# Moving the down-projection weight loads of the expert loop from the scalar queue to the sync queue, and rescheduling the bias-row prefetch and the wait for the expert order

A Trainium2 kernel in raw Bass, reviewed for correctness before it was run.

## The reference

~~~python
import jax
import jax.numpy as jnp
from jax import lax
import numpy as np
D_MODEL = 1024
BATCH = 1
SEQ = 512
DEPTH = 1
GLA_HEADS = 4
GLA_DK = D_MODEL // 8
GLA_DV = D_MODEL // 4
GLA_GATE_RANK = 16
GLA_TAU = 16.0
GLA_CHUNK = 64
GLA_K_WIDTH = GLA_HEADS * GLA_DK
GLA_V_WIDTH = GLA_HEADS * GLA_DV
ATT_GROUPS = ((128, 1), (512, 4), (2048, 16))
ATT_HEADS_PER_GROUP = 8
ATT_HEAD_DIM = 64
ATT_BLOCK = 128
ROT_DIM = ATT_HEAD_DIM // 4
ROPE_THETA = 500000.0
ATT_QKV_WIDTH = len(ATT_GROUPS) * ATT_HEADS_PER_GROUP * ATT_HEAD_DIM
ATT_OUT_WIDTH = ATT_HEADS_PER_GROUP * ATT_HEAD_DIM
IN_SPLIT_SIZES = (GLA_K_WIDTH, GLA_K_WIDTH, GLA_V_WIDTH, GLA_V_WIDTH, GLA_GATE_RANK,
                  ATT_QKV_WIDTH, ATT_QKV_WIDTH, ATT_QKV_WIDTH, D_MODEL, D_MODEL)
IN_WIDTH = sum(IN_SPLIT_SIZES)
N_EXPERTS = 32
TOP_K = 4
EXPERT_FF = D_MODEL
SWIGLU_LIMIT = 7.0
SWIGLU_ALPHA = 1.702
MOE_BLOCK = 128
EPS = 1e-5
kernel_name = 'hybrid_gla_dilated_attn_moe'
def rmsnorm(x, g):
    xf = x.astype(jnp.float32)
    y = xf * lax.rsqrt(jnp.mean(xf * xf, axis=-1, keepdims=True) + EPS)
    return (y * g.astype(jnp.float32)).astype(x.dtype)
def partial_rotary(t, pos):
    half = ROT_DIM // 2
    inv_freq = ROPE_THETA ** (-jnp.arange(half, dtype=jnp.float32) * (2.0 / ROT_DIM))
    ang = pos[:, None] * inv_freq[None, :]
    cos = jnp.cos(ang)[None, :, None, :]
    sin = jnp.sin(ang)[None, :, None, :]
    tf = t.astype(jnp.float32)
    r1 = tf[..., :half]
    r2 = tf[..., half:ROT_DIM]
    out = jnp.concatenate([r1 * cos - r2 * sin, r2 * cos + r1 * sin, tf[..., ROT_DIM:]], axis=-1)
    return out.astype(t.dtype)
def gla_chunked(q, k, v, log_decay):
    B, S, H, dk = q.shape
    C = GLA_CHUNK
    nc = S // C
    def chunks(t):
        return t.astype(jnp.float32).reshape(B, nc, C, H, t.shape[-1]).transpose(0, 3, 1, 2, 4)
    qc = chunks(q) * (dk ** -0.5)
    kc, vc, gc = chunks(k), chunks(v), chunks(log_decay)
    b = jnp.cumsum(gc, axis=3)
    b_last = b[:, :, :, -1:, :]
    qe = qc * jnp.exp(b)
    ke = kc * jnp.exp(-b)
    kd = kc * jnp.exp(b_last - b)
    causal = jnp.tril(jnp.ones((C, C), dtype=bool))
    A = jnp.where(causal, jnp.einsum('bhnid,bhnjd->bhnij', qe, ke), 0.0)
    o_intra = jnp.einsum('bhnij,bhnjv->bhniv', A, vc)
    U = jnp.einsum('bhnjd,bhnjv->bhndv', kd, vc)
    decay = jnp.exp(b_last[:, :, :, 0, :])
    def step(state, inp):
        dec, u = inp
        return dec[..., None] * state + u, state
    state0 = jnp.zeros((B, H, dk, vc.shape[-1]), jnp.float32)
    _, prev = lax.scan(step, state0, (decay.transpose(2, 0, 1, 3), U.transpose(2, 0, 1, 3, 4)))
    prev = prev.transpose(1, 2, 0, 3, 4)
    o_inter = jnp.einsum('bhnid,bhndv->bhniv', qe, prev)
    o = o_intra + o_inter
    return o.transpose(0, 2, 3, 1, 4).reshape(B, S, H, vc.shape[-1])
def dilated_group(q, k, v, window, dilation):
    B, S, H, hd = q.shape
    L = ATT_BLOCK
    steps = window // dilation
    unit = dilation * L
    Sp = -(-S // unit) * unit
    n = Sp // dilation
    nb = n // L
    def to_blocks(t):
        t = jnp.pad(t, ((0, 0), (0, Sp - S), (0, 0), (0, 0)))
        t = t.reshape(B, n, dilation, H, hd).transpose(0, 2, 3, 1, 4)
        return t.reshape(B, dilation, H, nb, L, hd)
    def with_prev(t):
        prev = jnp.concatenate([jnp.zeros_like(t[:, :, :, :1]), t[:, :, :, :-1]], axis=3)
        return jnp.concatenate([prev, t], axis=4)
    qb = to_blocks(q)
    kw = with_prev(to_blocks(k))
    vw = with_prev(to_blocks(v))
    s = jnp.einsum('brhnqe,brhnke->brhnqk', qb, kw, preferred_element_type=jnp.float32) * (hd ** -0.5)
    qi = jnp.arange(L)[:, None]
    ki = jnp.arange(2 * L)[None, :]
    dist = qi + L - ki
    band = (dist >= 0) & (dist <= steps)
    has_prev = (jnp.arange(nb)[:, None, None] > 0) | (ki >= L)[None]
    mask = band[None] & has_prev
    s = jnp.where(mask, s, -jnp.inf)
    mx = jnp.max(s, axis=-1, keepdims=True)
    e = jnp.exp(s - mx)
    den = jnp.sum(e, axis=-1, keepdims=True)
    o = jnp.einsum('brhnqk,brhnke->brhnqe', e / den, vw.astype(jnp.float32))
    lse = (mx + jnp.log(den))[..., 0]
    o = o.reshape(B, dilation, H, n, hd).transpose(0, 3, 1, 2, 4).reshape(B, Sp, H, hd)[:, :S]
    lse = lse.reshape(B, dilation, H, n).transpose(0, 3, 1, 2).reshape(B, Sp, H)[:, :S]
    return o, lse
def hybrid_mixer(xn, w_in, gla_gate_up, gla_gate_bias, gla_norm_g, w_branch_gla, w_branch_att, w_mix_out):
    B, S, D = xn.shape
    proj = xn @ w_in
    points = np.cumsum(IN_SPLIT_SIZES)[:-1].tolist()
    gq, gk, gv, gr, glr, aq, ak, av, gate_gla, gate_att = jnp.split(proj, points, axis=-1)
    log_decay = jax.nn.log_sigmoid((glr @ gla_gate_up + gla_gate_bias).astype(jnp.float32)) / GLA_TAU
    o = gla_chunked(gq.reshape(B, S, GLA_HEADS, GLA_DK), gk.reshape(B, S, GLA_HEADS, GLA_DK),
                    gv.reshape(B, S, GLA_HEADS, GLA_DV), log_decay.reshape(B, S, GLA_HEADS, GLA_DK))
    o = o * lax.rsqrt(jnp.mean(o * o, axis=-1, keepdims=True) + EPS) * gla_norm_g.astype(jnp.float32)
    o = o * jax.nn.silu(gr.reshape(B, S, GLA_HEADS, GLA_DV).astype(jnp.float32))
    y_gla = o.reshape(B, S, GLA_V_WIDTH).astype(xn.dtype)
    n_heads = len(ATT_GROUPS) * ATT_HEADS_PER_GROUP
    pos = jnp.arange(S, dtype=jnp.float32)
    aq = partial_rotary(aq.reshape(B, S, n_heads, ATT_HEAD_DIM), pos)
    ak = partial_rotary(ak.reshape(B, S, n_heads, ATT_HEAD_DIM), pos)
    av = av.reshape(B, S, n_heads, ATT_HEAD_DIM)
    outs, lses = [], []
    for g, (window, dilation) in enumerate(ATT_GROUPS):
        hs = slice(g * ATT_HEADS_PER_GROUP, (g + 1) * ATT_HEADS_PER_GROUP)
        o_g, lse_g = dilated_group(aq[:, :, hs], ak[:, :, hs], av[:, :, hs], window, dilation)
        outs.append(o_g)
        lses.append(lse_g)
    alpha = jax.nn.softmax(jnp.stack(lses), axis=0)
    y_att = jnp.sum(alpha[..., None] * jnp.stack(outs), axis=0)
    y_att = y_att.reshape(B, S, ATT_OUT_WIDTH).astype(xn.dtype)
    merged = (jax.nn.sigmoid(gate_gla) * (y_gla @ w_branch_gla)
              + jax.nn.sigmoid(gate_att) * (y_att @ w_branch_att))
    return merged @ w_mix_out
def moe(xn, router_w, router_b, w_gate_up, b_gate_up, w_down, b_down):
    N, D = xn.shape
    logits = (xn @ router_w + router_b).astype(jnp.float32)
    top_v, top_e = lax.top_k(logits, TOP_K)
    gates = jax.nn.softmax(top_v, axis=-1)
    M = N * TOP_K
    e_flat = top_e.reshape(M)
    g_flat = gates.reshape(M)
    tok = jnp.arange(M, dtype=jnp.int32) // TOP_K
    order = jnp.argsort(e_flat)
    e_s, tok_s, g_s = e_flat[order], tok[order], g_flat[order]
    counts = jnp.bincount(e_flat, length=N_EXPERTS)
    starts = jnp.cumsum(counts) - counts
    padded = (counts + MOE_BLOCK - 1) // MOE_BLOCK * MOE_BLOCK
    pstarts = jnp.cumsum(padded) - padded
    dest = pstarts[e_s] + jnp.arange(M, dtype=jnp.int32) - starts[e_s]
    n_blocks = -(-M // MOE_BLOCK) + N_EXPERTS
    P = n_blocks * MOE_BLOCK
    x_pad = jnp.zeros((P, D), xn.dtype).at[dest].set(xn[tok_s])
    block_end = jnp.cumsum(padded) // MOE_BLOCK
    block_expert = jnp.minimum(jnp.searchsorted(block_end, jnp.arange(n_blocks), side='right'), N_EXPERTS - 1)
    def expert_block(args):
        xb, e = args
        h = xb @ w_gate_up[e] + b_gate_up[e]
        gate = jnp.minimum(h[:, ::2], SWIGLU_LIMIT)
        up = jnp.clip(h[:, 1::2], -SWIGLU_LIMIT, SWIGLU_LIMIT)
        act = (up + 1.0) * (gate * jax.nn.sigmoid(SWIGLU_ALPHA * gate))
        return act @ w_down[e] + b_down[e]
    y_pad = lax.map(expert_block, (x_pad.reshape(n_blocks, MOE_BLOCK, D), block_expert)).reshape(P, D)
    contrib = y_pad[dest] * g_s[:, None].astype(y_pad.dtype)
    return jax.ops.segment_sum(contrib, tok_s, num_segments=N)
def setup_inputs(seed: int = 0) -> dict:
    key = jax.random.key(seed)
    ks = jax.random.split(key, 17)
    def nrm(k, shape, scale):
        return jax.random.normal(k, shape, jnp.float32) * scale
    return {
        'x': nrm(ks[0], (BATCH, SEQ, D_MODEL), 1.0),
        'norm_mix_g': 1.0 + nrm(ks[1], (DEPTH, D_MODEL), 0.02),
        'w_in': nrm(ks[2], (DEPTH, D_MODEL, IN_WIDTH), D_MODEL ** -0.5),
        'gla_gate_up': nrm(ks[3], (DEPTH, GLA_GATE_RANK, GLA_K_WIDTH), GLA_GATE_RANK ** -0.5),
        'gla_gate_bias': nrm(ks[4], (DEPTH, GLA_K_WIDTH), 0.1),
        'gla_norm_g': 1.0 + nrm(ks[5], (DEPTH, GLA_DV), 0.02),
        'w_branch_gla': nrm(ks[6], (DEPTH, GLA_V_WIDTH, D_MODEL), GLA_V_WIDTH ** -0.5),
        'w_branch_att': nrm(ks[7], (DEPTH, ATT_OUT_WIDTH, D_MODEL), ATT_OUT_WIDTH ** -0.5),
        'w_mix_out': nrm(ks[8], (DEPTH, D_MODEL, D_MODEL), D_MODEL ** -0.5),
        'norm_ffn_g': 1.0 + nrm(ks[9], (DEPTH, D_MODEL), 0.02),
        'router_w': nrm(ks[10], (DEPTH, D_MODEL, N_EXPERTS), D_MODEL ** -0.5),
        'router_b': nrm(ks[11], (DEPTH, N_EXPERTS), 0.01),
        'expert_w_gate_up': nrm(ks[12], (DEPTH, N_EXPERTS, D_MODEL, 2 * EXPERT_FF), D_MODEL ** -0.5),
        'expert_b_gate_up': nrm(ks[13], (DEPTH, N_EXPERTS, 2 * EXPERT_FF), 0.01),
        'expert_w_down': nrm(ks[14], (DEPTH, N_EXPERTS, EXPERT_FF, D_MODEL), EXPERT_FF ** -0.5),
        'expert_b_down': nrm(ks[15], (DEPTH, N_EXPERTS, D_MODEL), 0.01),
        'norm_final_g': 1.0 + nrm(ks[16], (D_MODEL,), 0.02),
    }
def reference(x, norm_mix_g, w_in, gla_gate_up, gla_gate_bias, gla_norm_g, w_branch_gla, w_branch_att,
              w_mix_out, norm_ffn_g, router_w, router_b, expert_w_gate_up, expert_b_gate_up,
              expert_w_down, expert_b_down, norm_final_g):
    B, S, D = x.shape
    h = x
    for l in range(DEPTH):
        h = h + hybrid_mixer(rmsnorm(h, norm_mix_g[l]), w_in[l], gla_gate_up[l], gla_gate_bias[l],
                             gla_norm_g[l], w_branch_gla[l], w_branch_att[l], w_mix_out[l])
        hn = rmsnorm(h, norm_ffn_g[l]).reshape(B * S, D)
        h = h + moe(hn, router_w[l], router_b[l], expert_w_gate_up[l], expert_b_gate_up[l],
                    expert_w_down[l], expert_b_down[l]).reshape(B, S, D)
    return rmsnorm(h, norm_final_g)
_drawn_inputs = setup_inputs
def setup_inputs(seed=0):
    import zlib
    import numpy as np
    out = dict(_drawn_inputs(seed))
    spreads = {}
    factors = {'expert_b_gate_up': 8.0, 'expert_b_down': 8.0, 'norm_final_g': 2.859}
    for name, (base, spread) in spreads.items():
        noise = np.random.default_rng([zlib.crc32(name.encode()), seed]).standard_normal(out[name].shape)
        drawn = base * np.exp(spread * noise) if base else spread * noise
        out[name] = jnp.asarray(drawn.astype(out[name].dtype))
    for name, factor in factors.items():
        out[name] = (out[name] * factor).astype(out[name].dtype)
    return out
~~~

## The kernel before

This version passed the check below.

Parts that the change does not touch are left out, as marked.

~~~python
import math
from contextlib import ExitStack, contextmanager
import numpy as np
import concourse.bass as bass
from concourse import mybir
F32 = mybir.dt.float32
F32R = mybir.dt.float32r
I32 = mybir.dt.int32
U32 = mybir.dt.uint32
ALU = mybir.AluOpType
ACT = mybir.ActivationFunctionType
AX = mybir.AxisListType
P = 128
SEQ, D_MODEL = 512, 1024
NB = SEQ // P
KT = D_MODEL // P
HALF_KT = KT // 2
COLS = 512
GLA_HEADS, GLA_DK, GLA_DV, GLA_CHUNK, GLA_RANK = 4, 128, 256, 64, 16
GLA_TAU = 16.0
GLA_K_WIDTH, GLA_V_WIDTH = GLA_HEADS * GLA_DK, GLA_HEADS * GLA_DV
N_CHUNKS = SEQ // GLA_CHUNK
ATT_GROUPS = ((128, 1), (512, 4), (2048, 16))
ATT_HEADS, HEAD_DIM, ROT_DIM, ROPE_THETA = 8, 64, 16, 500000.0
RES = 4
ATT_OUT = ATT_HEADS * HEAD_DIM
ATT_QKV = len(ATT_GROUPS) * ATT_OUT
ATT_KEYS = 2 * P + P + P
QUARTER = P // RES
MASKED = -1.0e30
COL_GQ = 0
COL_GK = COL_GQ + GLA_K_WIDTH
COL_GV = COL_GK + GLA_K_WIDTH
COL_GR = COL_GV + GLA_V_WIDTH
COL_GLR = COL_GR + GLA_V_WIDTH
COL_AQ = COL_GLR + GLA_RANK
COL_AV = COL_AQ + 2 * ATT_QKV
COL_GATE = COL_AV + ATT_QKV
N_EXPERTS, TOP_K, FF = 32, 4, D_MODEL
FIRST_SLOTS = 96
FEW_SLOTS = 64
ORDERED = slice(2, N_EXPERTS - 1)
N_ORDERED = ORDERED.stop - ORDERED.start
GROUPS_AT = tuple((FEW_SLOTS if p in range(ORDERED.start, ORDERED.stop) and (p - ORDERED.start) % 5 in (0, 2) else FIRST_SLOTS) // 32
                  for p in range(N_EXPERTS))
GROUPS_BEFORE = tuple(sum(GROUPS_AT[:p]) for p in range(N_EXPERTS + 1))
N_FEW = sum(n * 32 == FEW_SLOTS for n in GROUPS_AT)
N_MANY = N_ORDERED - N_FEW
# ... lines 49 to 56 left out
MOST_FURTHER = most_further()
SWIGLU_LIMIT, SWIGLU_ALPHA = 7.0, 1.702
EPS = 1e-5
def shape_constants():
# ... lines 61 to 67 left out
    c["rope_T"] = np.stack([np.tile(a[order].T, (ATT_HEADS, 1)) for order in (np.arange(SEQ), by_residue) for a in (cos, sin)],
# ... lines 69 to 98 left out
    for p in range(ORDERED.start, ORDERED.stop):
        if GROUPS_AT[p] * QUARTER == FEW_SLOTS:
            order.append(N_MANY + few)
            few += 1
        else:
            order.append(many)
            many += 1
    numbers = np.stack([np.array(order), np.arange(ORDERED.start, ORDERED.stop)]).astype(np.float32)
# ... lines 107 to 114 left out
CONSTANTS = shape_constants()
# ... lines 116 to 128 left out
class Kernel:
    def __init__(self, nc, t):
        self.nc, self.t, self.groups = nc, t, 0
    def sem(self, name):
        handle = self.nc.alloc_semaphore(name=name)
        if self.stage_sems is not None:
            self.stage_sems.append(handle)
        return handle
    @contextmanager
# ... lines 138 to 144 left out
    def sb(self, stack, name, shape, dt=F32):
        return stack.enter_context(self.nc.sbuf_tensor(name, shape, dt))
    def build(self):
        nc = self.nc
        with ExitStack() as top:
            self.stage_sems = None
            self.psum = top.enter_context(nc.psum_tensor("psum", [P, 8, COLS], F32))
# ... lines 152 to 165 left out
            self.normed = nc.dram_tensor("normed_rows", [SEQ, D_MODEL], F32).ap()
            self.total = nc.dram_tensor("residual_rows", [SEQ, D_MODEL], F32).ap()
            self.table = nc.dram_tensor("slots_of_experts", [(P + 1) * N_EXPERTS, 2], F32).ap()
            self.bias_table = nc.dram_tensor("biases_hi_lo", [N_EXPERTS, 4, 2, COLS], F32).ap()
            self.yg_away = nc.dram_tensor("y_glaT_away", [P, KT * SEQ], F32).ap()
# ... lines 171 to 175 left out
            with ExitStack() as late:
# ... lines 177 to 181 left out
                with ExitStack() as moe:
                    self.bias_split = self.sb(moe, "bias_hi_lo", [P, 2, COLS], F32R)
                    self.bias_rows = [self.sb(moe, f"bias_rows{u}", [P, COLS]) for u in range(2)]
                    self.bias_in = [self.sem(f"bias_rows_in{u}") for u in range(2)]
                    later = [self.sb(moe, f"expert_chunk_late{j}", [P, 2, self.WIDE]) for j in range(self.RING - self.GU)]
                    self.rowsT = self.sb(moe, "rowsT", [P, KT, FIRST_SLOTS])
                    self.actT = self.sb(moe, "activationsT", [P, self.PER_HALF, 2, FIRST_SLOTS])
# ... lines 189 to 191 left out
                    self.sb(moe, "unused", [P, 224])
                    self.chunk_loaded = [self.sem(f"expert_chunk_loaded{j}") for j in range(self.RING)]
                    first = [self.sb(moe, f"expert_chunk{j}", [P, 2, self.WIDE]) for j in range(self.GU)]
                    self.expert_ring = first + [later[j] for j in (0, 2, 6, 1, 3, 7, 4, 5)]
                    self.weight_rows = self.sb(moe, "weights_hi_hi_lo", [P, NB, 3, N_EXPERTS], F32R)
# ... lines 197 to 213 left out
                    self.moe = {n: self.sem("moe_" + n) for n in (
                        "tables_in", "weight_rows", "weights_turned", "used", "gu", "sig", "p", "act", "act_turned", "aT_out",
                        "y_out", "scattered", "hot", "listed", "none", "index", "pieces", "gathered", "x_turned", "x_out",
                        "cleared", "passed", "weights_out", "hot_turned", "hotT", "y_hi", "y_lo", "totals", "table_cleared",
                        "records", "placed", "lists_in", "ordered", "all_pieces", "last_weight", "half_set", "summed", "squared", "means",
                        "powed", "done")}
                    self.residual_stored, self.normed_stored = self.sem("residual_stored"), self.sem("normed_stored")
# ... lines 221 to 282 left out
    def multiply_block(self, pe, c, b, bank, tokens, weights_stay=False, lhs=None):
        x_hi, x_lo = lhs or (self.x_hi, self.x_lo)
        for kk in range(HALF_KT):
            k = HALF_KT * c + kk
# ... lines 287 to 293 left out
            for n, (stationary, moving) in enumerate(passes):
                last = pe.matmul(bank, stationary, moving, start=(k == 0 and n == 0), stop=(k == KT - 1 and n == 2))
        return last
    def w_in_chunk(self, col):
# ... lines 298 to 307 left out
    def run_groups(self, kind, engine, base, n, source=None, tokens=None, weights_stay=False, lhs=None,
                   evacuate=None, next_split=False):
        def step(i, last):
# ... lines 311 to 315 left out
            else:
                split = self.split_hi if kind == "hi" else self.split_lo
                more = next_split or not last
                if more:
                    split(engine, g + 1, 0)
# ... lines 321 to 335 left out
    def gla(self, stack):
        nc, t = self.nc, self.t
        H, L = GLA_HEADS, SEQ
# ... lines 339 to 348 left out
    def gla_stage(self, stack, qk, v, sg, b_sum, mask, kdT, decay):
        nc, t = self.nc, self.t
        H, L = GLA_HEADS, SEQ
        GROUPS_QK, GROUPS_V, GROUPS_R = 2 * GLA_K_WIDTH // COLS, GLA_V_WIDTH // COLS, GLA_V_WIDTH // COLS
# ... lines 353 to 356 left out
        C, STEPS, LAST_UPDATE = GLA_CHUNK, 2 * NB, N_CHUNKS - 1
# ... lines 358 to 397 left out
        S = {n: self.sem("gla_" + n) for n in (
# ... lines 399 to 415 left out
        with nc.Block() as block:
# ... lines 417 to 455 left out
            def _(pe):
# ... lines 457 to 490 left out
                def inside_chunks(d):
# ... lines 492 to 495 left out
                    for j in range(2):
                        if n:
                            pe.matmul(o_of(d, j), at[:, d % 3, j, :], v[:, n, values(2 * pair + j)], start=(j == 0), stop=False)
                        else:
                            for c in range(2):
                                rows = slice(c * C, (c + 1) * C)
                                pe.matmul(o_of(d, j)[rows, :], at[:, d % 3, j, rows], v[:, n, values(2 * pair + j)],
                                          start=(j == 0), stop=(c == 0 and j == 1))
                def from_states(d):
                    n, pair = place(d)
# ... lines 506 to 555 left out
                for k in range(KT):
                    for n, xT in enumerate((self.x_hi, self.x_lo)):
                        last = pe.matmul(self.bank[4], w_lr_split[:, k].rearrange("p g n -> p (g n)"), xT[:, k, :],
                                         start=(k == 0 and n == 0), stop=(k == KT - 1 and n == 1))
                last.then_inc(lr_full, 1)
                self.multiply_group(pe, base_k, None, weights_stay=True)
# ... lines 562 to 682 left out
            def _(dve):
# ... lines 684 to 808 left out
                for d in range(STEPS):
# ... lines 810 to 812 left out
                    if d:
                        mean_squares(d - 1)
                    if more and 2 * place(d + 1)[0] + 1 < LAST_UPDATE:
                        states(d + 1, 1)
                    if d:
# ... lines 818 to 824 left out
    def attention(self, stack):
        G = len(ATT_GROUPS)
# ... lines 827 to 833 left out
    def attention_stage(self, stack, q, k, near, v, mask):
        nc, t = self.nc, self.t
        G, HALF = len(ATT_GROUPS), ROT_DIM // 2
# ... lines 837 to 842 left out
        HEADS, TILES = ATT_HEADS, ATT_KEYS // P
        PAIRS = RES * HEADS // 2
        BUFS, T_BUFS = 4, 4
# ... lines 846 to 854 left out
        MOVES = HEADS
# ... lines 856 to 867 left out
        S = {n: self.sem("att_" + n) for n in ("scores", "max_done", "exp_done", "inverted", "probs_done", "probs_turned",
                                               "probsT", "pv_done", "pair_out")}
        mask_in = [self.sem(f"att_mask_in{i}") for i in range(2)]
        SCALE = HEAD_DIM ** -0.5
# ... lines 872 to 874 left out
        with nc.Block() as block:
# ... lines 876 to 906 left out
            def _(pe):
# ... lines 908 to 940 left out
                def values(j):
# ... lines 942 to 947 left out
                    Q = QUARTER
# ... lines 949 to 1048 left out
            def _(dve):
# ... lines 1050 to 1068 left out
                def mask_and_max(m):
                    r, u = m // HEADS, m % BUFS
                    if m % HEADS == 0 and r >= 2:
                        dve.wait_ge(mask_in[r % 2], 16)
                    dve.wait_ge(S["scores"], m + 1)
# ... lines 1074 to 1111 left out
    def mix_and_route(self, stack):
        nc, t = self.nc, self.t
        GATES, GLA, MIX = 2 * D_MODEL // COLS, D_MODEL // COLS, D_MODEL // COLS
# ... lines 1115 to 1121 left out
        S = {n: self.sem("mix_" + n) for n in ("y_hi", "y_lo", "x_in", "att_gated", "added", "merged_hi", "merged_lo",
# ... lines 1123 to 1156 left out
        R = {n: self.sem("route_" + n) for n in ("in", "bias_in", "bias_hi", "bias_lo", "half_set", "squared", "early", "means",
# ... lines 1158 to 1160 left out
        E_S = self.moe
        bias, raw_bias = self.bias_split, self.expert_ring[7][:, 0, 0:COLS]
        down_bias, raw_down = self.down_bias, self.expert_ring[6][0:3 * E, 0, :]
        COLS_OF = lambda i: slice(i * COLS, (i + 1) * COLS)
        with nc.Block() as block:
            @block.sync
            def _(sp):
# ... lines 1168 to 1199 left out
                sp.dma_start(self.bias_table.rearrange("e m s n -> (e m) s n"), bias[:].bitcast(F32)).then_inc(R["bias_stored"], 16)
                for k in range(6, self.GU):
                    self.load_gate_up(sp, k, 0, k)
                sp.wait_ge(R["bias_stored"], 16)
                sp.wait_ge(R["rows_cleared"], 2)
                for e in range(2):
                    self.load_bias_rows(sp, e, e)
                for b in range(NB):
                    if b == NB - 1:
                        sp.wait_ge(R["halfway"], 1)
                        for q in range(3):
                            self.load_gate_up(sp, self.body_chunk(0, q), 1, q)
                    sp.wait_ge(self.bank_free[b], last_mix + 1)
                    sp.dma_start(self.total[b * P:(b + 1) * P, :], h[:, b, :]).then_inc(self.residual_stored, 16)
# ... lines 1214 to 1216 left out
                for q in range(3, 6):
                    self.load_gate_up(sp, self.body_chunk(0, q), 1, q)
            @block.gpsimd
            def _(pool):
# ... lines 1221 to 1238 left out
            def _(pe):
# ... lines 1240 to 1249 left out
                for c in range(2):
                    pe.wait_ge(self.lo_done[c], base_att + 1)
                    for b in range(NB):
# ... lines 1253 to 1255 left out
                        for k in range(HALF_KT):
                            col = slice(b * P, (b + 1) * P)
                            for n, (w, y) in enumerate(((self.whi, ya_hi), (self.whi, ya_lo), (self.wlo, ya_hi))):
                                last = pe.matmul(bank, w[c][:, k, col], y[:, k, :], start=(k == 0 and n == 0),
                                                 stop=(k == HALF_KT - 1 and n == 2))
                        last.then_inc(self.bank_full[b] if c else att_full[b], 1)
                        if c == 0 and b == NB - 1:
                            pe.wait_ge(att_full[b], 1)
                            pe.sem_inc(self.chunk_used, 1)
# ... lines 1265 to 1286 left out
                def router(n):
                    b, f = divmod(n, 2)
                    pe.wait_ge(R["scaled_w"], 1)
                    pe.wait_ge(R["hT_out"], n + 1)
                    if b >= 2 and f == 0:
                        pe.wait_ge(R["read"], b - 1)
                    for k in range(HALF_KT):
                        last = pe.matmul(self.bank[6 + b % 2][:, 0:E], hT[:, b % 2, HALF_KT * f + k, :],
                                         rw[:, HALF_KT * f + k, :], start=(f == 0 and k == 0), stop=(f == 1 and k == HALF_KT - 1))
                    last.then_inc(R["routed"], 1)
                for c, b in ((0, 0), (0, 1), (1, 0), (1, 1), (0, 2)):
# ... lines 1298 to 1544 left out
    CHUNKS, PER_HALF, WIDE = 12, 4, 1024
    RING = 16
    GU, PER_BODY, BUFFERS = 8, 12, 4
    PARTS, GROUPS = P // QUARTER, FIRST_SLOTS // QUARTER
    PIECE = D_MODEL // PARTS
    FURTHER = MOST_FURTHER
    def body_chunk(self, e, q):
        return self.GU + self.PER_BODY * e + q
    def load_gate_up(self, sp, c, e, k):
        src = self.t["expert_w_gate_up"][0][bass.ds(e, 1), k * P:(k + 1) * P, :]
        self.load_chunk(sp, c, src.rearrange("a p (k n) -> p (a k) n", k=2))
    def load_down(self, sp, c, e, q):
        src = self.t["expert_w_down"][0][bass.ds(e, 1), 2 * q * P:(2 * q + 2) * P, :]
        self.load_chunk(sp, c, src.rearrange("a (p k) n -> p (a k) n", p=P))
    def load_bias_rows(self, sp, e, u):
        rows = self.bias_rows[u % 2]
        for j in range(self.GROUPS):
# ... lines 1562 to 1564 left out
    def load_chunk(self, sp, c, src):
        r = c % self.RING
        sp.dma_start(self.expert_ring[r][:], src).then_inc(self.chunk_loaded[r], 16)
    def chunk_here(self, pe, c):
        pe.wait_ge(self.chunk_loaded[c % self.RING], 16 * (c // self.RING + 1))
        return self.expert_ring[c % self.RING]
    def list_hot(self, dve, e):
        dve.wait_ge(self.moe["listed"], min(e, 2))
# ... lines 1573 to 1607 left out
    def order_experts(self, dve):
# ... lines 1609 to 1619 left out
        link(dve.tensor_reduce(place[:], pick[:], AX.X, ALU.add))
        dve.tensor_copy(self.expert_at[:, ORDERED], place[:]).then_inc(self.moe["ordered"], 1)
        link(dve.memset(self.room[:], float(FIRST_SLOTS)))
        link(dve.tensor_scalar(by_count[:], by_count[:], float(N_MANY), -float(FIRST_SLOTS - FEW_SLOTS), ALU.is_ge, ALU.mult))
        link(dve.tensor_tensor(self.room[:, ORDERED], self.room[:, ORDERED], by_count[:], ALU.add))
    def expert_in(self, engine, place):
        if place not in range(ORDERED.start, ORDERED.stop):
            return place
# ... lines 1628 to 1648 left out
    def experts(self, stack):
        nc, t = self.nc, self.t
        E, GU, BODY, RING = N_EXPERTS, self.GU, self.PER_BODY, self.RING
        G, PARTS, PIECE, Q = self.GROUPS, self.PARTS, self.PIECE, QUARTER
        GROUPS, BEFORE = GROUPS_AT, GROUPS_BEFORE
# ... lines 1654 to 1674 left out
        S = self.moe
# ... lines 1676 to 1730 left out
        def gate_up_chunk(pe, c, e, k, x=xT):
            w = chunk_here(pe, c)
            for j, bank in enumerate(h_banks[0:GROUPS[e]]):
                for p in range(PARTS):
                    last = pe.matmul(bank[part_rows(p), :], x[:, k, part_rows(j)], w[:, p // 2, p % 2 * COLS:(p % 2 + 1) * COLS],
                                     start=False, stop=(k == KT - 1))
            last.then_inc(S["used"], 1)
        def down_chunk(pe, c, e, q):
            w = chunk_here(pe, c)
            for kk in range(2):
                for j in range(GROUPS[e]):
                    for p in range(PARTS):
                        last = pe.matmul(y_of(j)[part_rows(p), :], aT[:, q, kk, part_rows(j)], w[:, kk, p * PIECE:(p + 1) * PIECE],
                                         start=(q == 0 and kk == 0), stop=(q == 3 and kk == 1))
            last.then_inc(S["used"], 1)
        def last_down_chunk(pe, c, q):
            w = chunk_here(pe, c)
            for kk in range(2):
                for m, bank in enumerate(last_banks):
                    last = pe.matmul(bank[taken, :], as_act(xT)[:, q, kk, :], w[:, kk, m * COLS:(m + 1) * COLS],
                                     start=(q == 0 and kk == 0), stop=(q == 3 and kk == 1))
            last.then_inc(S["used"], 1)
        def body_pe(pe, e):
            more = e < E - 2
            for q in range(BODY):
                c = self.body_chunk(e, q)
                if q == 0:
                    pe.wait_ge(S["x_out"], 2 * e + 4)
                    if e == 0:
                        pe.wait_ge(S["gu"], 2)
                        gate_up_bias(pe, 1)
                if q < GU:
                    gate_up_chunk(pe, c, e + 1, q)
                else:
                    if q == GU:
                        pe.wait_ge(S["aT_out"], BEFORE[e + 1])
                        if e:
                            pe.wait_ge(S["y_out"], BEFORE[e])
                    if q == BODY - 2 and e == E - 2:
                        turn_act(pe, E - 1, range(2))
                    if q == BODY - 1 and e == E - 2:
                        turn_act(pe, E - 1, range(2, GROUPS[E - 1]))
                    down_chunk(pe, c, e, q - GU)
                if q == 2:
                    turn_act(pe, e, range(2))
                if q == 3:
                    turn_act(pe, e, range(2, GROUPS[e]))
                if q == 9 and more:
                    turn_rows(pe, e + 2)
                    pe.wait_ge(S["gu"], 2 * e + 4)
                    gate_up_bias(pe, e + 2)
        def gate_sigmoid(act, e, first=False):
            act.wait_ge(S["gu"], 2 * e + 1)
            if not first:
                act.wait_ge(S["act"], e)
            act.activation(held(sg, e), held(gv, e), ACT.Sigmoid, scale=SWIGLU_ALPHA).then_inc(S["sig"], 1)
        def rows_out(act, e):
            act.wait_ge(S["used"], self.body_chunk(e, BODY - 1) + 1)
            act.wait_ge(S["pieces"], 2 * e + 2)
            if e:
                act.wait_ge(S["scattered"], 16 * BEFORE[e])
            for j in range(GROUPS[e]):
                act.activation(y[:, j * PIECE:(j + 1) * PIECE], y_of(j), ACT.Copy,
                               scale=self.piece_weight[e % self.BUFFERS][:, j:j + 1]).then_inc(S["y_out"], 1)
        def body_act(act, e):
            act_back(act, e, aT)
            gate_sigmoid(act, e + 1)
            if e == 1:
                act.wait_ge(S["ordered"], 1)
            expert = self.expert_in(act, e + 1)
            for q in range(BODY - GU):
                c = self.body_chunk(e + 1, GU + q if e + 1 < LAST else q)
                act.wait_ge(S["used"], c - RING + 1)
                self.load_down(act, c, expert, q)
            if e < E - 2:
                rows_back(act, e + 2, xT)
            else:
                act_back(act, E - 1, as_act(xT))
            rows_out(act, e)
        def swiglu(dve, e, c, first=False):
            dve.wait_ge(S["used"], c + 1)
            if not first:
                dve.wait_ge(S["act"], e)
            by_row = lambda v: held(v, e).rearrange("t (j k p) -> t j k p", k=2, p=P)
            dve.tensor_scalar(by_row(gv), gates_ups(e)[:, :, :, :, 0], SWIGLU_LIMIT, None, ALU.min).then_inc(S["gu"], 1)
            dve.tensor_scalar(by_row(uv), gates_ups(e)[:, :, :, :, 1], SWIGLU_LIMIT, -SWIGLU_LIMIT, ALU.min,
                              ALU.max).then_inc(S["gu"], 1)
            dve.wait_ge(S["gu"], 2 * e + 2)
            dve.scalar_tensor_tensor(out=held(uv, e), in0=held(uv, e), scalar=1.0, in1=held(gv, e), op0=ALU.add,
                                     op1=ALU.mult).then_inc(S["p"], 1)
            dve.wait_ge(S["p"], e + 1)
            dve.wait_ge(S["sig"], e + 1)
            if not first:
                dve.wait_ge(S["act_turned"], BEFORE[e])
            dve.tensor_tensor(held(a, e), held(uv, e), held(sg, e), ALU.mult).then_inc(S["act"], 1)
        def body_dve(dve, e):
            more = e < E - 2
            if more:
                u = (e + 2) % self.BUFFERS
                if e > 1:
                    dve.wait_ge(S["scattered"], 16 * BEFORE[e - 1])
                at = bass.ds(self.expert_in(dve, e + 2), 1)
                list_take(dve, at, u)
                pieces_take(dve, at, u)
            else:
                list_hot(dve, E - 1)
            swiglu(dve, e + 1, self.body_chunk(e, GU - 1))
        def further_experts(dve):
            link = self.link("dve", dve)
            link(dve.tensor_tensor(cmp[:], self.past[:].unsqueeze(1).to_broadcast([P, self.FURTHER, E]),
                                   starts[:].unsqueeze(2).to_broadcast([P, self.FURTHER, E]), ALU.is_le))
            link(dve.tensor_reduce(be[:], cmp[:], AX.X, ALU.add))
            link(dve.tensor_scalar(self.block_expert[:], be[:], float(E - 1), None, ALU.min))
        def bias_products(pe, b):
            for m in range(2):
                pe.matmul(sums[b][:, m, :], self.weightsT[:, b * P:(b + 1) * P], self.down_bias[:, m * COLS:(m + 1) * COLS],
                          start=True, stop=False)
        def hi_products(pe, b):
            for m in range(2):
                pe.wait_ge(S["y_hi"], m + 1)
                pe.matmul(sums[b][:, m, :], hotT[taken, b, :], y_hi[taken, m * COLS:(m + 1) * COLS], start=False, stop=False)
        def lo_products(pe, b):
            for m in range(2):
                pe.wait_ge(S["y_lo"], m + 1)
                last = pe.matmul(sums[b][:, m, :], hotT[taken, b, :], y_lo[taken, m * COLS:(m + 1) * COLS], start=False, stop=True)
            last.then_inc(S["totals"], 1)
        def add_total(dve, b):
            dve.wait_ge(total_in[b], 16)
            dve.wait_ge(S["totals"], b + 1)
            dve.tensor_tensor(self.total_sb[b], self.total_sb[b], sums[b].rearrange("p m n -> p (m n)"),
                              ALU.add).then_inc(S["summed"], 1)
        LAST = E - 1
        def over_bodies(engine, body):
            for e in range(LAST):
                body(engine, e)
        with nc.Block() as block:
            @block.sync
            def _(sp):
                self.load_gate_up(sp, self.body_chunk(0, 6), 1, 6)
                sp.wait_ge(self.normed_stored, 16 * NB)
                self.load_gate_up(sp, self.body_chunk(0, 7), 1, 7)
                sp.dma_start(starts[:], t["block_starts"]).then_inc(S["tables_in"], 16)
                sp.dma_start(quadrant[:], t["quadrant"]).then_inc(S["tables_in"], 16)
                sp.dma_start(self.h[:, 3, :], t["norm_final_g"].unsqueeze(0).partition_broadcast(P).rearrange("p a n -> p (a n)")
                             ).then_inc(S["tables_in"], 16)
                at_place = [0, 1]
                def body(sp, e):
                    if e == 1:
                        sp.wait_ge(S["ordered"], 1)
                    if e:
                        at_place.append(self.expert_in(sp, e + 1))
                    for q in range(BODY):
                        c = self.body_chunk(e, q)
                        if c >= RING and (q < GU or e == 0):
                            sp.wait_ge(S["used"], c - RING + 1)
                            if q < GU:
                                self.load_gate_up(sp, c, at_place[e + 1], q)
                            else:
                                self.load_down(sp, c, at_place[e], q - GU)
                        if q == 0 and e:
                            self.load_bias_rows(sp, at_place[e + 1], e + 1)
                over_bodies(sp, body)
                for b in range(NB):
                    sp.wait_ge(S["used"], self.body_chunk(LAST - 1, b // 2) + 1)
                    sp.wait_ge(S["scattered"], 16 * BEFORE[LAST])
                    sp.dma_start(self.total_sb[b], self.total[b * P:(b + 1) * P, :]).then_inc(total_in[b], 16)
                for b in range(NB - 1):
                    sp.wait_ge(S["done"], b + 1)
                    sp.dma_start(t["out"][0, b * P:(b + 1) * P, :], fin[b]).then_inc(self.out_stored, 16)
                for m in range(2):
                    at = slice(m * COLS, (m + 1) * COLS)
                    sp.wait_ge(S["done"], NB + m)
                    sp.dma_start(t["out"][0, SEQ - P:SEQ, at], fin[NB - 1][:, at]).then_inc(self.out_stored, 16)
                further_sp(sp)
                sp.wait_ge(self.out_stored, 16 * (NB + 1))
            @block.gpsimd
            def _(pool):
                pool.memset(half[:], -0.5).then_inc(S["half_set"], 1)
                self.last_row = pool.to_reg(SEQ - 1)
                last = pool.to_reg((FIRST_SLOTS + 1) * E - 1)
                self.last_piece = pool.to_reg(SEQ * PARTS - 1)
                pool.wait_ge(S["table_cleared"], 16)
                pool.wait_ge(S["records"], 3)
                for j in range(TOP_K):
                    self.list_place(pool, 0, j, last)
                gather(pool, 1, 1)
                for b in range(1, NB):
                    for j in range(TOP_K):
                        self.list_place(pool, b, j, last)
                pool.wait_ge(S["placed"], 16 * NB * TOP_K)
                pool.dma_start(self.lists[:].rearrange("p e n -> p (e n)"),
                               self.table[E:, :].rearrange("(p e) n -> p (e n)", e=E)).then_inc(S["lists_in"], 16)
                for p in range(PARTS):
                    pool.dma_start(self.piece_lists[part_rows(p)].rearrange("p j e n -> p j (e n)"),
                                   self.table[E:(FIRST_SLOTS + 1) * E, :].rearrange("(j p e) n -> p j (e n)", j=G, e=E)
                                   ).then_inc(S["lists_in"], 16)
                def body(pool, e):
                    if e < E - 2:
                        gather(pool, e + 2, (e + 2) % self.BUFFERS)
                    scatter(pool, e, e % self.BUFFERS)
                over_bodies(pool, body)
                pool.wait_ge(S["half_set"], 1)
                for b in range(NB):
                    pool.wait_ge(S["means"], b + 1)
                    pool.tensor_tensor(rs[:, b:b + 1], ss[:, b:b + 1], half[:], ALU.pow).then_inc(S["powed"], 1)
                pool.wait_ge(S["scattered"], 16 * BEFORE[LAST])
                further_pool(pool)
            @block.scalar
            def _(act):
                rows_back(act, 0, as_rows(aT))
                act.wait_ge(S["weights_turned"], 1)
                act.copy(self.weightsT[:], self.bank[5][0:3 * E, :]).then_inc(S["weights_out"], 1)
                rows_back(act, 1, xT)
                gate_sigmoid(act, 0, first=True)
                over_bodies(act, body_act)
                act.wait_ge(S["used"], self.body_chunk(LAST, 3) + 1)
                act.wait_ge(S["last_weight"], 1)
                for m, bank in enumerate(last_banks):
                    act.activation(y_hi[taken, m * COLS:(m + 1) * COLS], bank[taken, :], ACT.Copy,
                                   scale=last_weight[taken, 0:1]).then_inc(S["y_hi"], 1)
                for b in range(NB):
                    act.wait_ge(S["summed"], b + 1)
                    if b >= 2:
                        act.wait_ge(S["squared"], b - 1)
                    act.activation(squares[b % 2][:], self.total_sb[b], ACT.Square,
                                   accum_out=ss[:, b:b + 1]).then_inc(S["squared"], 1)
                further_act(act)
            @block.vector
            def _(dve):
# ... lines 1960 to 1963 left out
                dve.wait_ge(self.normed_stored, 16 * NB)
                swiglu(dve, 0, GU - 1, first=True)
                dve.wait_ge(S["lists_in"], 16 * (1 + PARTS))
                dve.scalar_tensor_tensor(out=self.piece_rows[:].rearrange("p e j -> p j e"), in0=self.piece_lists[:, :, :, 0],
                                         scalar=float(PARTS), in1=quadrant[:].unsqueeze(2).to_broadcast([P, G, E]),
                                         op0=ALU.mult, op1=ALU.add).then_inc(S["all_pieces"], 1)
                dve.tensor_copy(last_weight[:], self.lists[:, LAST, 1:2]).then_inc(S["last_weight"], 1)
                for e in range(2):
                    pieces_take(dve, bass.ds(e, 1), e)
# ... lines 1973 to 2001 left out
            def _(pe):
# ... lines 2003 to 2008 left out
                pe.wait_ge(S["x_out"], 2)
                for c in range(GU):
                    gate_up_chunk(pe, c, 0, c, as_rows(aT))
                    if c == 5:
# ... lines 2013 to 2028 left out
                for q in range(4):
                    last_down_chunk(pe, self.body_chunk(LAST, q), q)
                pe.wait_ge(S["hot"], 3)
                for b in range(NB):
# ... lines 2033 to 2035 left out
                bias_products(pe, 0)
                pe.wait_ge(S["y_out"], BEFORE[LAST])
                bias_products(pe, 1)
                pe.wait_ge(S["hotT"], 1)
# ... lines 2040 to 2049 left out
    def further_memory(self, stack):
        E, W, RING = N_EXPERTS, self.WIDE, 4
        F = self.further = {}
        F["ring"] = [self.sb(stack, f"further_chunk{j}", [P, 2, W]) for j in range(RING)]
        F["bias"] = self.sb(stack, "further_biases", [E, 2 * W])
        F["rows"] = self.sb(stack, "further_rows", [P, W])
# ... lines 2056 to 2072 left out
    def further_blocks(self):
        nc, t = self.nc, self.t
        E, N, W, RING = N_EXPERTS, self.CHUNKS, self.WIDE, 4
        wgu, wd = t["expert_w_gate_up"][0], t["expert_w_down"][0]
        F = self.further
# ... lines 2078 to 2081 left out
        S = {n: self.sem("further_" + n) for n in (
            "in", "cleared", "place", "hot", "listed", "none", "index", "gathered", "x_turned", "xT", "picked", "used",
            "h_full", "split", "sig", "p", "act", "a_turned", "aT", "y_full", "y_out", "scattered", "passed", "half_set",
            "total_out", "squared", "means", "powed", "done")}
        total, total_in = self.total_sb, self.sem("further_total_in")
        loaded = [self.sem(f"further_loaded{j}") for j in range(RING)]
        flat = lambda ap: ap.rearrange("p k n -> p (k n)")
        def when_any(engine, body, first=None, then=None):
# ... lines 2090 to 2101 left out
        def further_sp(sp):
# ... lines 2103 to 2110 left out
            def body(i):
                e = expert_of(sp, i)
                for j in range(N):
                    half, k = divmod(j, self.PER_HALF)
                    rows_ = slice(k * 2 * P, (k + 1) * 2 * P)
                    src = wd[bass.ds(e, 1), rows_, :] if half == 2 else wgu[bass.ds(e, 1), rows_, half * W:(half + 1) * W]
                    sp.wait_ge(S["used"], N * i + j + 1)
                    sp.dma_start(ring[j % RING][:], src.rearrange("a (k p) n -> p (a k) n", p=P)).then_inc(loaded[j % RING], 16)
            def again():
                sp.wait_ge(S["scattered"], 16 * self.FURTHER)
# ... lines 2121 to 2210 left out
        def further_pe(pe):
            pe.sem_inc(S["used"], RING)
            def turn(src, f_done):
                for f in range(2):
# ... lines 2215 to 2218 left out
            def body(i):
# ... lines 2220 to 2231 left out
                for j in range(N):
                    half, k = divmod(j, self.PER_HALF)
                    banks = [self.bank[2 * half + m] for m in range(2)]
                    if j == 2 * self.PER_HALF:
# ... lines 2236 to 2238 left out
                        pe.wait_ge(S["index"], 2 * i + 2)
                    if k == 0 and half < 2:
                        for m, bank in enumerate(banks):
                            col = half * W + m * COLS
                            pe.matmul(bank, pick[:], bias[:, col:col + COLS], start=True, stop=False)
                    pe.wait_ge(loaded[j % RING], 16 * ((N // RING) * i + j // RING + 1))
                    x = aT if half == 2 else xT
                    for kk in range(2):
                        for m, bank in enumerate(banks):
                            last = pe.matmul(bank, x[:, 2 * k + kk, :], ring[j % RING][:, kk, m * COLS:(m + 1) * COLS],
                                             start=(half == 2 and k == 0 and kk == 0), stop=(k == self.PER_HALF - 1 and kk == 1))
                    last.then_inc(S["used"], 1)
                    if j == 2 * self.PER_HALF - 1:
                        pe.wait_ge(S["used"], N * i + j + 1 + RING)
                        pe.sem_inc(S["h_full"], 1)
                pe.wait_ge(S["used"], N * i + N + RING)
                pe.sem_inc(S["y_full"], 1)
            when_any(pe, body, lambda: pe.wait_ge(S["in"], 64))
        return further_sp, further_pool, further_act, further_dve, further_pe
_OUT = ("out", (1, SEQ, D_MODEL), F32)
def kernel(**inputs):
# ... lines 2260 to 2263 left out
    for name, a in list(inputs.items()) + list(CONSTANTS.items()):
        a = np.ascontiguousarray(a)
        arrays[f"in_{name}"] = a
        tensors[name] = nc.dram_tensor(f"in_{name}", a.shape, mybir.dt.from_np(a.dtype), kind="ExternalInput").ap()
    name, shape, dt = _OUT
    tensors[name] = nc.dram_tensor(name, shape, dt, kind="ExternalOutput").ap()
# ... lines 2270 to 2273 left out
~~~

## The change

The change makes the sync engine issue every expert weight chunk in ring order, so that the scalar engine no longer stops in mid-body to wait for ring slots and start DMAs. The sync engine reads each ordered expert's index one body earlier and keeps it in `at_place` for both the gate-up and the down loads. Bias rows are now fetched two places ahead, at the fifth chunk of bodies 1 to 29 and at the ninth of body 0. The last expert's four down chunks follow the loop.

~~~diff
--- before.py
+++ after.py
@@ -1794,15 +1794,8 @@
                                scale=self.piece_weight[e % self.BUFFERS][:, j:j + 1]).then_inc(S["y_out"], 1)
         def body_act(act, e):
             act_back(act, e, aT)
             gate_sigmoid(act, e + 1)
-            if e == 1:
-                act.wait_ge(S["ordered"], 1)
-            expert = self.expert_in(act, e + 1)
-            for q in range(BODY - GU):
-                c = self.body_chunk(e + 1, GU + q if e + 1 < LAST else q)
-                act.wait_ge(S["used"], c - RING + 1)
-                self.load_down(act, c, expert, q)
             if e < E - 2:
                 rows_back(act, e + 2, xT)
             else:
                 act_back(act, E - 1, as_act(xT))
@@ -1874,23 +1867,26 @@
                 sp.dma_start(self.h[:, 3, :], t["norm_final_g"].unsqueeze(0).partition_broadcast(P).rearrange("p a n -> p (a n)")
                              ).then_inc(S["tables_in"], 16)
                 at_place = [0, 1]
                 def body(sp, e):
-                    if e == 1:
-                        sp.wait_ge(S["ordered"], 1)
-                    if e:
-                        at_place.append(self.expert_in(sp, e + 1))
                     for q in range(BODY):
+                        if q == (4 if e else GU) and e < E - 2:
+                            if e == 0:
+                                sp.wait_ge(S["ordered"], 1)
+                            at_place.append(self.expert_in(sp, e + 2))
+                            self.load_bias_rows(sp, at_place[e + 2], e + 2)
                         c = self.body_chunk(e, q)
-                        if c >= RING and (q < GU or e == 0):
+                        if c >= RING:
                             sp.wait_ge(S["used"], c - RING + 1)
                             if q < GU:
                                 self.load_gate_up(sp, c, at_place[e + 1], q)
                             else:
                                 self.load_down(sp, c, at_place[e], q - GU)
-                        if q == 0 and e:
-                            self.load_bias_rows(sp, at_place[e + 1], e + 1)
                 over_bodies(sp, body)
+                for q in range(4):
+                    c = self.body_chunk(LAST, q)
+                    sp.wait_ge(S["used"], c - RING + 1)
+                    self.load_down(sp, c, LAST, q)
                 for b in range(NB):
                     sp.wait_ge(S["used"], self.body_chunk(LAST - 1, b // 2) + 1)
                     sp.wait_ge(S["scattered"], 16 * BEFORE[LAST])
                     sp.dma_start(self.total_sb[b], self.total[b * P:(b + 1) * P, :]).then_inc(total_in[b], 16)
~~~

## The check

The check is the build for the chip, then a run in the instruction-level simulator with its race detector on. The run must end, and the outputs must be finite and agree with the reference within bounds. The ways it can end:

A. it passes
B. a data race: two accesses to the same memory (SBUF, PSUM or DRAM) that nothing orders, a PSUM bank conflict among them
C. a semaphore race: a wait that different increments can meet, or an increment or clear that is not ordered with a wait and can change what the wait sees
D. deadlock or hang: instructions wait on each other for ever, whether the build finds the cycle, the simulator stops, or the run times out
E. NaN or inf turns up in an output or on the way
F. wrong values: finite, but they differ from the reference by more than the check allows
G. a read of memory that was never written or still holds another tile's data, or an access out of bounds
H. the build refuses the kernel: no space, an operand or instruction that the hardware rules do not allow, or a check of the builder such as low-precision accumulation
I. the chip stops the program with an error

## The review, before the run

Numbers used: `body_chunk(e, q)` is 8 + 12e + q and the ring has 16 slots. A load of chunk c waits for `used >= c - 15`. PE raises `used` to c + 1 when chunk c is done.

**Ring slots and `chunk_loaded`.** SP now issues c = 16..379 in order, then 380..383 after the loop. Each load follows `sp.wait_ge(S["used"], c - RING + 1)`, so the previous tenant of the slot has been consumed. There is one DMA per slot and turn, so the 16-per-turn count in `chunk_here` still holds. PE consumes in the same order, so no cycle appears. The last loads need `used` 365..368 and the residual loads need 369 or more, so the tail order is sound.

**`at_place`.** It starts as [0, 1]. Bodies 0..29 append places 2..31. Body e reads entries e + 1 and e, and body 30 reads entry 31, so all indices exist. A register value now lives for about two bodies instead of one. That is safe if `expert_in` gives a fresh value per call; its tail is not shown.

**`ordered`.** SP waits for it in body 0, before chunk 16. `body_dve(0)` already calls `expert_in(dve, 2)`, so the order must exist before it, and nothing visible on that path needs chunk 16. No deadlock is found.

**Waits removed from ACT.** The deleted waits reached `used >= 12e + 16`, which also covered the reuse of `xT` in `rows_back(act, e + 2, xT)`. `gate_sigmoid(act, e + 1)` still waits on `gu`, which DVE raises only after `used >= 12e + 16`. `rows_back` also needs PE's transposes, issued after the last reader of `xT`. `aT` and `y` keep the waits in `rows_out`. These are safe.

**`bias_rows`, the place that deserves the least trust.** There are two buffers, chosen by `u % 2`. SP writes them by DMA, and PE reads them in `gate_up_bias` as the first product into each bank (`gate_up_chunk` uses `start=False`). No semaphore says that a buffer is free, so `used` must do so.

Before, body e loaded bias e + 1 after `used >= 12e - 7`, with ample slack. Now body e loads bias e + 2 over bias e. At q = 4 the call stands before that trip's wait, so only q = 3's wait has passed: `used >= 12e - 4`.

For e >= 2, `gate_up_bias(pe, e)` runs in PE body e - 2 at q = 9, before chunk 12e - 6. Its completion is implied by `used >= 12e - 5`, because the Trainium skill's PSUM page says matmuls start and complete in program order. That is one count of slack.

For e = 1 the reader is elsewhere. Bias 1 is consumed by the special case `if e == 0: pe.wait_ge(S["gu"], 2); gate_up_bias(pe, 1)`, after chunk 7 and before chunk 8. Only `used >= 9` proves that read done. SP's last wait before loading bias 3 into `bias_rows[1]` is for c = 23, which is `used >= 8`. The wait for 9 belongs to c = 24, issued just after the bias DMA.

With `used` at 8, PE still waits for DVE's two clamps (`gu >= 2`) while SP may already start the bias DMA. `ordered` comes from DVE and says nothing about this PE read. No visible wait orders the two, so the DMA write and the matmul read of `bias_rows[1]` race. The same DMAs also raise `bias_in[1]` without order against PE's wait for bias 1.

Body 0 is also thin. Bias 2 goes over bias 0 with only `ordered` in front, because no `used` wait has been emitted there. It is safe only if `ordered` comes after PE's read of bias 0.

**Shapes, dtypes, space, numerics.** Tiles, access patterns and arithmetic are unchanged, so no build refusal or NaN is expected.

A hidden wait inside `load_bias_rows` could rescue it, but the semaphore list names nothing suitable.

Chances: A 0.10, B 0.73, C 0.07, D 0.03, E 0.01, F 0.04, G 0.01, H 0.01, I 0.00.

Forecast: B.

## The result

The version failed with a semaphore race.

~~~text
SemaphoreRace: PE (I-10699) waits for semaphore $123 bias_rows_in1 >= 48, which can be met by SP (I-3725) (incremented it to 16), SP (I-3726) (incremented it to 32), SP (I-3727) (incremented it to 48) and also by SP (I-5249) (incremented it to 64), SP (I-5250) (incremented it to 80), SP (I-5251) (incremented it to 96): on hardware the wait may pass after either.
~~~

## The repair

A later version passed the same check. Against the failing version:

~~~diff
--- before.py
+++ after.py
@@ -1861,25 +1861,28 @@
             def _(sp):
                 self.load_gate_up(sp, self.body_chunk(0, 6), 1, 6)
                 sp.wait_ge(self.normed_stored, 16 * NB)
                 self.load_gate_up(sp, self.body_chunk(0, 7), 1, 7)
                 sp.dma_start(starts[:], t["block_starts"]).then_inc(S["tables_in"], 16)
                 sp.dma_start(quadrant[:], t["quadrant"]).then_inc(S["tables_in"], 16)
                 sp.dma_start(self.h[:, 3, :], t["norm_final_g"].unsqueeze(0).partition_broadcast(P).rearrange("p a n -> p (a n)")
                              ).then_inc(S["tables_in"], 16)
                 at_place = [0, 1]
+                def next_place(sp, e):
+                    at_place.append(self.expert_in(sp, e))
+                    self.load_bias_rows(sp, at_place[e], e)
                 def body(sp, e):
+                    if e == 1:
+                        sp.wait_ge(S["ordered"], 1)
+                        next_place(sp, 2)
                     for q in range(BODY):
-                        if q == (4 if e else GU) and e < E - 2:
-                            if e == 0:
-                                sp.wait_ge(S["ordered"], 1)
-                            at_place.append(self.expert_in(sp, e + 2))
-                            self.load_bias_rows(sp, at_place[e + 2], e + 2)
+                        if q == 5 and 0 < e < E - 2:
+                            next_place(sp, e + 2)
                         c = self.body_chunk(e, q)
                         if c >= RING:
                             sp.wait_ge(S["used"], c - RING + 1)
                             if q < GU:
                                 self.load_gate_up(sp, c, at_place[e + 1], q)
                             else:
                                 self.load_down(sp, c, at_place[e], q - GU)
                 over_bodies(sp, body)
                 for q in range(4):
~~~

## Why

**The numbers in the message.** The two semaphores in `bias_in` are named `bias_rows_in0` and `bias_rows_in1`. `load_bias_rows` loops over `range(self.GROUPS)`, and `GROUPS` is 96 // 32 = 3. With 16 per DMA, one call is worth 48.

The first load of `bias_rows[1]` is expert 1's, issued in `mix_and_route` by `for e in range(2)`. It takes the count to 16, 32, 48. The second is for place 3 and takes it to 64, 80, 96. PE's wait for `>= 48` is therefore the wait for expert 1's biases.

**Where the two sides stand.** PE performs `gate_up_bias(pe, 1)` at the top of `body_pe(pe, 0)`, behind `x_out >= 4` and `gu >= 2`. That is after chunk 7, which raises `used` to 8, and before chunk 8, which raises it to 9. Of the `used` counts, 9 is the first that proves that the wait is over.

SP loads place 3 in body 1 under `if q == (4 if e else GU) and e < E - 2:`. This stands before that trip's own wait. The last wait passed is for q = 3, c = 23, so `used >= 8`. The wait for `used >= 9` belongs to c = 24 and follows the bias DMAs. With `used` at 8, PE may still stand before its bias wait while SP sends the second set. The wait can then be met by either set, as the tool says.

The old code loaded place 3 in body 2, after the wait for c = 32, `used >= 17`. For e >= 2 the new position is covered: bias e is read before chunk 12e - 6, so `used >= 12e - 5` suffices, and q = 3 gives 12e - 4. Expert 1, whose bias is handled in a special place, falls outside; the load over expert 0's bias is a separate case, treated below.

**The repair.** The line that removes the reported race is `if q == 5 and 0 < e < E - 2:`. In body 1 the wait for c = 24 now comes first, so `used >= 9` holds before the DMAs start. PE has by then passed its wait and, running in order, the bias products before chunk 8. This is a cure: it adds the missing order and protects the buffer's contents by the same edge. Changing 4 to 5 alone should clear this message (not run).

The block `if e == 1:` with `next_place(sp, 2)` concerns the other buffer. Place 2 had been loaded in body 0 at q = 8 behind `ordered` alone. It now follows body 0's waits, up to `used >= 4` for c = 19. Bias 0 belongs before chunk 0, because `gate_up_chunk` uses `start=False`. The helper `next_place` only groups two existing statements.

**Not settled.** Whether the load of place 2 raced in the failing version depends on where DVE raises `ordered`, and the tool names only `bias_rows_in1`. No run reports the matching data race on `bias_rows[1]`, though the same order was missing there.

## On a chip

It could do harm: the code lets the DMA of place 3's biases overwrite `bias_rows[1]` before PE has used expert 1's, which would give finite wrong values with no error. The page "DMA: Bandwidth & Descriptors" of the Trainium skill adds that DMAs in flight on one semaphore can fill each other's counts, but expert 1's set was issued a stage earlier and has probably landed by then. Whether chip timing ever opens the window is not shown.

## The review in hindsight

The review found the cause and chose another letter. It worked out the exact place: "Only `used >= 9` proves that read done. SP's last wait before loading bias 3 into `bias_rows[1]` is for c = 23, which is `used >= 8`."

It also wrote "The same DMAs also raise `bias_in[1]` without order against PE's wait for bias 1." That sentence is the tool's message in other words, yet C received 0.07 and B 0.73.

The unchecked assumption was that the memory access would be reported before the semaphore. Both objections come from one missing edge. On PE the wait on `bias_in[1]` must stand before the matmul that reads the buffer, so if the read is not ordered before the new DMA by anything later than the wait, the wait deserves at least as much weight. The choice called for splitting the chance between B and C.

The warning about body 0 was sound as a doubt. The repair moved that load behind `used` waits as well, though no run shows that it raced.

## What to carry to other kernels

When a prefetch moves earlier in a ring of buffers, recompute for every buffer which count proves that the previous consumer is done, and check the first trips separately, because their consumers can stand outside the loop's regular pattern. Note on which side of a trip's own wait the new DMA stands: here one trip's difference was 8 against 9. A DMA that reuses both a buffer and its completion semaphore must be ordered after the consumer's wait as well as after its read. If that edge is missing, expect a checker to object to the semaphore, the memory or both.
